# A change to a kernel

A Trainium2 kernel in Tile. Each change is traced through the code before it is run; then its result is given, and at the end why.

## The reference

~~~python
import math
import jax, jax.numpy as jnp
from jax import lax
import numpy as np
D_MODEL = 2048
BATCH = 1
SEQ = 1024
DEPTH = 1
N_MIXERS = 3
HEAD_DIM = 64
N_HEADS = D_MODEL // HEAD_DIM
BRANCH = N_HEADS * HEAD_DIM
N_KV_A = N_HEADS // 8
KV_A = N_KV_A * HEAD_DIM
WINDOW = 128
BLOCK = 128
NORM_EPS = 1e-6
NEG = -1e30
A_COLS = BRANCH + 2 * KV_A + BRANCH
B_COLS = 4 * BRANCH
C_COLS = 4 * BRANCH + N_HEADS
kernel_name = "hybrid_swa_stickbreak_fox_trunk"
def _n_layers_of(kind):
    return sum(1 for i in range(DEPTH) if i % N_MIXERS == kind)
def _alibi_slopes(n):
    return jnp.asarray(2.0 ** (-8.0 * np.arange(1, n + 1, dtype=np.float32) / n), dtype=jnp.float32)
def rmsnorm(x, g):
    xf = x.astype(jnp.float32)
    r = lax.rsqrt(jnp.mean(xf * xf, axis=-1, keepdims=True) + NORM_EPS)
    return (xf * r * g.astype(jnp.float32)).astype(x.dtype)
def swa_sink_mixer(h, w_in, sinks):
    B, S, _ = h.shape
    nb = S // BLOCK
    G = N_HEADS // N_KV_A
    q, k, v, z = jnp.split(h @ w_in, [BRANCH, BRANCH + KV_A, BRANCH + 2 * KV_A], axis=-1)
    q = q.reshape(B, nb, BLOCK, N_KV_A, G, HEAD_DIM).astype(jnp.float32)
    k = k.reshape(B, nb, BLOCK, N_KV_A, HEAD_DIM).astype(jnp.float32)
    v = v.reshape(B, nb, BLOCK, N_KV_A, HEAD_DIM).astype(jnp.float32)
    def band(a):
        prev = jnp.concatenate([jnp.zeros_like(a[:, :1]), a[:, :-1]], axis=1)
        return jnp.concatenate([prev, a], axis=2)
    kb, vb = band(k), band(v)
    scores = jnp.einsum('bnqhgd,bnkhd->bnhgqk', q, kb) * (HEAD_DIM ** -0.5)
    qi = jnp.arange(BLOCK)[:, None]
    kj = jnp.arange(2 * BLOCK)[None, :]
    dist = (qi + BLOCK - kj).astype(jnp.float32)
    s_pos = jnp.arange(nb)[:, None, None] * BLOCK - BLOCK + kj[None]
    valid = (dist >= 0) & (dist < WINDOW) & (s_pos >= 0)
    slopes = _alibi_slopes(N_HEADS).reshape(N_KV_A, G)
    scores = scores - slopes[:, :, None, None] * dist
    scores = jnp.where(valid[None, :, None, None], scores, NEG)
    sink = sinks.astype(jnp.float32).reshape(N_KV_A, G)
    sink_col = jnp.broadcast_to(sink[None, None, :, :, None, None], scores.shape[:-1] + (1,))
    p = jax.nn.softmax(jnp.concatenate([scores, sink_col], axis=-1), axis=-1)[..., :-1]
    o = jnp.einsum('bnhgqk,bnkhd->bnqhgd', p, vb).reshape(B, S, BRANCH)
    return o, z
def stick_breaking_mixer(h, w_in):
    B, S, _ = h.shape
    nb = S // BLOCK
    q, k, v, z = jnp.split(h @ w_in, 4, axis=-1)
    q = q.reshape(B, nb, BLOCK, N_HEADS, HEAD_DIM).transpose(1, 0, 3, 2, 4).astype(jnp.float32)
    k = k.reshape(B, S, N_HEADS, HEAD_DIM).astype(jnp.float32)
    v = v.reshape(B, S, N_HEADS, HEAD_DIM).astype(jnp.float32)
    s_pos = jnp.arange(S)
    scale = HEAD_DIM ** -0.5
    def block(args):
        qb, n = args
        t_pos = n * BLOCK + jnp.arange(BLOCK)
        logits = jnp.einsum('bhqd,bshd->bhqs', qb, k) * scale
        before = s_pos[None, :] < t_pos[:, None]
        log_fail = jnp.where(before, jax.nn.log_sigmoid(-logits), 0.0)
        incl = lax.cumsum(log_fail, axis=3, reverse=True)
        suffix = jnp.concatenate([incl[..., 1:], jnp.zeros_like(incl[..., :1])], axis=-1)
        a = jnp.where(before, jnp.exp(jax.nn.log_sigmoid(logits) + suffix), 0.0)
        return jnp.einsum('bhqs,bshd->bqhd', a, v)
    o = lax.map(block, (q, jnp.arange(nb)))
    o = o.transpose(1, 0, 2, 3, 4).reshape(B, S, BRANCH)
    return o, z
def forgetting_mixer(h, w_in, b_f):
    B, S, _ = h.shape
    nb = S // BLOCK
    q, k, v, z, f_logit = jnp.split(h @ w_in, [BRANCH, 2 * BRANCH, 3 * BRANCH, 4 * BRANCH], axis=-1)
    log_f = jax.nn.log_sigmoid(f_logit.astype(jnp.float32) + b_f.astype(jnp.float32))
    cum = lax.cumsum(log_f, axis=1).transpose(0, 2, 1)
    q = q.reshape(B, nb, BLOCK, N_HEADS, HEAD_DIM).transpose(1, 0, 3, 2, 4).astype(jnp.float32)
    cq = cum.reshape(B, N_HEADS, nb, BLOCK).transpose(2, 0, 1, 3)
    k = k.reshape(B, S, N_HEADS, HEAD_DIM).astype(jnp.float32)
    v = v.reshape(B, S, N_HEADS, HEAD_DIM).astype(jnp.float32)
    s_pos = jnp.arange(S)
    scale = HEAD_DIM ** -0.5
    def block(args):
        qb, cqb, n = args
        t_pos = n * BLOCK + jnp.arange(BLOCK)
        logits = jnp.einsum('bhqd,bshd->bhqs', qb, k) * scale + cqb[..., :, None] - cum[:, :, None, :]
        causal = s_pos[None, :] <= t_pos[:, None]
        p = jax.nn.softmax(jnp.where(causal, logits, NEG), axis=-1)
        return jnp.einsum('bhqs,bshd->bqhd', p, v)
    o = lax.map(block, (q, cq, jnp.arange(nb)))
    o = o.transpose(1, 0, 2, 3, 4).reshape(B, S, BRANCH)
    return o, z
def setup_inputs(seed: int = 0) -> dict:
    key = jax.random.key(seed)
    ks = jax.random.split(key, 12)
    n_a, n_b, n_c = _n_layers_of(0), _n_layers_of(1), _n_layers_of(2)
    f32 = jnp.float32
    nrm = jax.random.normal
    return {
        "x": nrm(ks[0], (BATCH, SEQ, D_MODEL), f32),
        "g_pre": 1.0 + 0.02 * nrm(ks[1], (DEPTH, D_MODEL), f32),
        "g_post": 1.0 + 0.02 * nrm(ks[2], (DEPTH, D_MODEL), f32),
        "w_in_a": nrm(ks[3], (n_a, D_MODEL, A_COLS), f32) * D_MODEL ** -0.5,
        "w_out_a": nrm(ks[4], (n_a, BRANCH, D_MODEL), f32) * BRANCH ** -0.5,
        "sinks_a": 0.5 * nrm(ks[5], (n_a, N_HEADS), f32),
        "w_in_b": nrm(ks[6], (n_b, D_MODEL, B_COLS), f32) * D_MODEL ** -0.5,
        "w_out_b": nrm(ks[7], (n_b, BRANCH, D_MODEL), f32) * BRANCH ** -0.5,
        "w_in_c": nrm(ks[8], (n_c, D_MODEL, C_COLS), f32) * D_MODEL ** -0.5,
        "b_f_c": 1.0 + 5.0 * jax.random.uniform(ks[9], (n_c, N_HEADS), f32),
        "w_out_c": nrm(ks[10], (n_c, BRANCH, D_MODEL), f32) * BRANCH ** -0.5,
    }
def reference(x, g_pre, g_post, w_in_a, w_out_a, sinks_a, w_in_b, w_out_b, w_in_c, b_f_c, w_out_c):
    for i in range(DEPTH):
        kind, j = i % N_MIXERS, i // N_MIXERS
        h = rmsnorm(x, g_pre[i])
        if kind == 0:
            o, z = swa_sink_mixer(h, w_in_a[j], sinks_a[j])
            w_out = w_out_a[j]
        elif kind == 1:
            o, z = stick_breaking_mixer(h, w_in_b[j])
            w_out = w_out_b[j]
        else:
            o, z = forgetting_mixer(h, w_in_c[j], b_f_c[j])
            w_out = w_out_c[j]
        y = (o.astype(z.dtype) * jax.nn.silu(z)) @ w_out
        x = x + rmsnorm(y, g_post[i])
    return x
_drawn_inputs = setup_inputs
def setup_inputs(seed=0):
    import zlib
    import numpy as np
    out = dict(_drawn_inputs(seed))
    spreads = {}
    factors = {}
    for name, (base, spread) in spreads.items():
        noise = np.random.default_rng([zlib.crc32(name.encode()), seed]).standard_normal(out[name].shape)
        drawn = base * np.exp(spread * noise) if base else spread * noise
        out[name] = __import__('jax').numpy.asarray(drawn.astype(out[name].dtype))
    for name, factor in factors.items():
        out[name] = (out[name] * factor).astype(out[name].dtype)
    return out
~~~

## The kernel

This version passes the check below. Parts that the changes do not touch are left out, as marked.

~~~python
from contextlib import ExitStack
import numpy as np
import concourse.bass as bass
import concourse.tile as tile
from concourse import mybir
from concourse.masks import make_identity
from concourse._compat import with_exitstack
F32 = mybir.dt.float32
F32R = mybir.dt.float32r
BF16 = mybir.dt.bfloat16
I32 = mybir.dt.int32
U32 = mybir.dt.uint32
AF = mybir.ActivationFunctionType
ALU = mybir.AluOpType
AX = mybir.AxisListType
P = 128
D = 2048
SEQ = 1024
HALF = 512
NB = HALF // P
KC = D // P
NH = 32
HD = 64
NKV = 4
NPAIR = NH // 2
COL_K = D
COL_V = D + NKV * HD
COL_Z = D + 2 * NKV * HD
EPS = 1e-6
NEG8 = -8e30
SLOPES = [float(s) for s in 2.0 ** (-8.0 * np.arange(1, NH + 1, dtype=np.float32) / NH)]
RAW_BUFS = 4
SPLIT_BUFS = 3
# ... lines 34 to 39 stand in the diff
    tc: tile.TileContext,
    x: bass.AP,
    g_pre: bass.AP,
    g_post: bass.AP,
    w_in: bass.AP,
    w_out: bass.AP,
    sinks: bass.AP,
    out: bass.AP,
):
    nc = tc.nc
    xf = x.rearrange("b s d -> (b s) d")
    of = out.rearrange("b s d -> (b s) d")
    w1 = w_in.rearrange("o k c -> (o k) c")
    w2 = w_out.rearrange("o k c -> (o k) c")
    const = ctx.enter_context(tc.tile_pool(name="const", bufs=1))
    kvp = ctx.enter_context(tc.tile_pool(name="kvp", bufs=1))
    hp = ctx.enter_context(tc.tile_pool(name="hp", bufs=1))
    up = ctx.enter_context(tc.tile_pool(name="up", bufs=1))
    gp = ctx.enter_context(tc.tile_pool(name="gp", bufs=RAW_BUFS))
    sm = ctx.enter_context(tc.tile_pool(name="sm", bufs=4))
    dram = ctx.enter_context(tc.tile_pool(name="dram", bufs=1, space=bass.MemoryType.DRAM))
    ps = ctx.enter_context(tc.tile_pool(name="ps", bufs=2, space=bass.MemoryType.PSUM))
    grow = const.tile([KC, P], F32, name="grow")
    nc.sync.dma_start(grow, g_pre.rearrange("o (k p) -> (o k) p", p=P))
    ident = const.tile([P, P], F32, name="ident")
    make_identity(nc, ident)
    setup = tc.tile_pool(name="setup", bufs=1)
# ... lines 67 to 69 left out
    nc.gpsimd.affine_select(
        out=maskf, in_=maskf, pattern=[[1, P]], compare_op=ALU.is_gt, fill=0.0, base=0, channel_multiplier=-1
    )
    mask = const.tile([P, P], U32, name="mask")
    nc.vector.tensor_copy(mask, maskf)
    disti = stp.tile([P, P], I32, name="disti")
    nc.gpsimd.iota(disti, pattern=[[-1, P]], base=0, channel_multiplier=1)
    distb = const.tile([P, P], F32, name="distb")
    nc.vector.tensor_copy(distb, disti)
    nc.vector.scalar_tensor_tensor(distb, maskf, float(P), distb, op0=ALU.mult, op1=ALU.add)
    nc.vector.tensor_scalar(distb, distb, -8.0, None, op0=ALU.mult)
    setup.__exit__(None, None, None)
    neg8 = const.tile([P, 1], F32, name="neg8")
    nc.vector.memset(neg8, NEG8)
    mhalf = const.tile([P, 1], F32, name="mhalf")
    nc.vector.memset(mhalf, -0.5)
    sink8 = const.tile([P, NH], F32, name="sink8")
    ssp = const.tile([P, 2, NB, 4], F32, name="ssp")
    r2 = const.tile([P, 2, NB], F32, name="r2")
    ssx = const.tile([P, NB, 4], F32, name="ssx")
    rcol = const.tile([P, NB], F32, name="rcol")
    rrow = const.tile([P, HALF], F32, name="rrow")
# ... lines 92 to 98 stand in the diff
        v = sm.tile([P, n], F32, tag="rs_v", name="rs_v")
        nc.vector.tensor_scalar(v, ss, 1.0 / D, rest, op0=ALU.mult, op1=ALU.add)
        r0 = sm.tile([P, n], F32, tag="rs_r", name="rs_r")
        nc.gpsimd.tensor_tensor(r0, v, mhalf.broadcast_to([P, n]) if n > 1 else mhalf, op=ALU.pow)
        w = sm.tile([P, n], F32, tag="rs_w", name="rs_w")
        nc.vector.scalar_tensor_tensor(w, r0, -0.5, r0, op0=ALU.mult, op1=ALU.mult)
        nc.vector.tensor_tensor(w, w, v, op=ALU.mult)
        nc.vector.scalar_tensor_tensor(dst, w, 1.5, r0, op0=ALU.add, op1=ALU.mult)
    def src_in(col, g):
        return w1[g * 512 : (g + 1) * 512, col : col + P].rearrange("(k p) c -> p k c", p=P)
    def src_v(g):
        return w1[g * 256 : (g + 1) * 256, COL_V : COL_V + 256].rearrange("(k p) c -> p k c", p=P)
    def src_out(c, k):
        return w2[k * P : (k + 1) * P, c * 512 : (c + 1) * 512]
    stream = []
    for g in range(8):
        stream.append((src_v(g), 2, "v0"))
    for half in range(2):
        if half:
            for g in range(8):
                stream.append((src_v(g), 2, "v"))
        for t in range(2):
            for g in range(4):
                stream.append((src_in(COL_K + t * P, g), 4, "k"))
        for p in range(NPAIR):
            for col in (p * P, COL_Z + p * P):
                for g in range(4):
                    stream.append((src_in(col, g), 4, "in"))
        for c in range(3 if half else 4):
            for k in range(KC):
                stream.append((src_out(c, k), 1, "out"))
# ... lines 130 to 136 stand in the diff
        while state["dma"] < min(limit, len(stream)):
            i = state["dma"]
            src, nk, _ = stream[i]
            raw = gp.tile([P, 512], F32, tag="raw", name="raw")
            nc.sync.dma_start(raw.rearrange("p (k c) -> p k c", k=nk) if nk > 1 else raw, src)
            raws[i] = raw
            state["dma"] += 1
    def pump_split(limit):
        while state["split"] < min(limit, len(stream)):
            i = state["split"]
            pump_dma(i + 1)
            raw = raws.pop(i)
            kind = stream[i][2]
            if isinstance(kind, int):
                hi, lo = wl[0][:, kind, :], wl[1][:, kind, :]
            else:
                hi = gp.tile([P, 512], F32R, tag="g_hi", name="g_hi", bufs=SPLIT_BUFS)
                lo = gp.tile([P, 512], F32R, tag="g_lo", name="g_lo", bufs=SPLIT_BUFS)
            nc.scalar.copy(hi, raw)
            nc.vector.tensor_tensor(lo, raw, hi.bitcast(F32), op=ALU.subtract)
            splits[i] = (hi, lo)
            state["split"] += 1
    def next_granule(look_split=LOOK_SPLIT, look_dma=LOOK_DMA):
        while isinstance(stream[state["use"]][2], int):
            state["use"] += 1
        i = state["use"]
        state["use"] += 1
        pump_split(i + 1 + look_split)
        pump_dma(i + 1 + look_dma)
        return splits.pop(i)
# ... lines 167 to 173 stand in the diff
        nc.scalar.activation(h[0][:, k, :], pt, AF.Copy, scale=gcol[:, k : k + 1])
        nc.vector.scalar_tensor_tensor(
            h[1][:, k, :], pt, gcol[:, k : k + 1], h[0][:, k, :].bitcast(F32), op0=ALU.mult, op1=ALU.subtract
        )
    def x_square(xs, c, junks, pin=lambda i: i):
        for b in range(NB):
            acc = ssx[:, b, c : c + 1]
            if b < 2:
                pin(nc.scalar.activation(junks[0], xs[:, b, :], AF.Square, accum_out=acc))
            else:
                pin(
                    nc.vector.tensor_tensor_reduce(
                        out=junks[1], in0=xs[:, b, :], in1=xs[:, b, :], scale=1.0, scalar=0.0,
                        op0=ALU.mult, op1=ALU.add, accum_out=acc,
                    )
                )
    def x_scales():
        ms = sm.tile([P, NB], F32, tag="ms", name="ms")
# ... lines 192 to 198 stand in the diff
    def broadcast_row(dst, row):
# ... lines 200 to 211 stand in the diff
        pk3 = k32.rearrange("p (b j) -> p b j", j=P)
        for i in range(2):
            kv = 2 * t + i
            src = pk3[i * HD : (i + 1) * HD]
            o = (1 - i) * HD
            a = i * HD
            kh = k_hi[a : a + HD, kv, 1:5, :]
            nc.scalar.copy(kh, src)
            nc.vector.tensor_copy(k_hi[o : o + HD, kv, 1:5, :], kh.bitcast(F32))
            nc.vector.tensor_tensor(k_lo[a : a + HD, kv, 1:5, :], src, kh.bitcast(F32), op=ALU.subtract)
            nc.vector.tensor_copy(k_lo[o : o + HD, kv, 1:5, :], k_lo[a : a + HD, kv, 1:5, :].bitcast(F32))
    def passes(gr, h):
        return ((gr[0], h[0]), (gr[1], h[0]), (gr[0], h[1]))
    def in_slot(acc, h, g, fresh, done):
        gr = next_granule()
        for i in range(4):
            k = g * 4 + i
            for j, (w, hh) in enumerate(passes(gr, h)):
                nc.tensor.matmul(
                    acc,
                    lhsT=w[:, i * P : (i + 1) * P],
                    rhs=hh[:, k, :],
# ... lines 234 to 245 stand in the diff
                else:
                    nc.tensor.matmul(
                        s_ps[:, hh, :],
                        lhsT=q,
                        rhs=kt[:, kv, b : b + 2, :].rearrange("p b j -> p (b j)"),
                        start=j == 0,
                        stop=j == 1,
                    )
        m3 = mask.unsqueeze(1).broadcast_to([P, 2, P])
        if first:
# ... lines 256 to 262 stand in the diff
            h = 2 * p + hh
# ... lines 264 to 270 stand in the diff
                op1=ALU.max,
                accum_out=m[:, hh : hh + 1],
            )
        nm = sm.tile([P, 2], F32, tag="nm", name="nm")
        nc.vector.tensor_scalar(nm, m, -0.125, None, op0=ALU.mult)
        den = sm.tile([P, 2], F32, tag="den", name="den")
        for hh in range(2):
            nc.scalar.activation(
                t[:, hh, :], t[:, hh, :], AF.Exp, bias=nm[:, hh : hh + 1], scale=0.125, accum_out=den[:, hh : hh + 1]
            )
        rec = sm.tile([P, 2], F32, tag="rec", name="rec")
# ... lines 282 to 396 stand in the diff
    def y_scale(half, b):
        ss = sm.tile([P, 1], F32, tag="ss", name="ss")
        nc.vector.tensor_reduce(ss, ssp[:, half, b, :], axis=AX.X, op=ALU.add)
        rsqrt(r2[:, half, b : b + 1], ss)
    def finalize(pool, b, c):
        rows, cols = slice(b * P, (b + 1) * P), slice(c * 512, (c + 1) * 512)
        yt = pool.tile([P, 512], F32, tag="xt1", name="fin_y", bufs=4)
        xt = pool.tile([P, 512], F32, tag="xt1", name="fin_x", bufs=4)
        nc.sync.dma_start(yt, y_dram[rows, cols])
        nc.sync.dma_start(xt, xf[rows, cols])
        def finish():
            nc.vector.scalar_tensor_tensor(yt, yt, r2[:, 0, b : b + 1], xt, op0=ALU.mult, op1=ALU.add)
# ... lines 409 to 420 stand in the diff
                    start=k == 0 and j == 0 and b % 2 == 0,
# ... lines 422 to 440 stand in the diff
        nc.vector.tensor_copy(gcol, gps)
        x_cols(2, 4)
        pump_dma(2)
        x_cols(4, 6)
        pump_split(1)
        pump_dma(3)
        pvs = v_accs()
        def x_piece(k):
            x_transpose(xall[:, :, k * P : (k + 1) * P], k, h0)
        x_piece(0)
        x_piece(1)
        x_cols(6, 8)
        nc.sync.dma_start(sink8, sinks.broadcast_to([P, NH]))
        nc.gpsimd.tensor_scalar(sink8, sink8, 8.0, None, op0=ALU.mult)
        for k in range(KC):
            if k % 2 == 0:
                gr = next_granule(1, 3)
                if k + 8 < KC:
                    x_cols(k + 8, k + 10)
            v_slot(pvs, h0, k, gr)
            if k + 2 < KC:
                x_piece(k + 2)
            if k == KC - 3:
                for c in range(3):
                    x_square(xall[:, :, c * 512 : (c + 1) * 512], c, junks, tc.keep_in_program_order)
            if k == KC - 1:
                x_square(xall[:, :, 3 * 512 :], 3, junks, tc.keep_in_program_order)
        x_scales()
        for b in range(NB):
# ... lines 470 to 491 stand in the diff
        hp.tile([P, KC, HALF], F32R, tag="hl", name="h_lo1"),
    )
    with tc.tile_pool(name="out0", bufs=1) as op:
        junks = [op.tile([P, 512], BF16, name=f"junk1{i}") for i in range(2)]
        xts = {}
        def prep_load(c):
            xts[c] = op.tile([P, NB, 512], F32, tag="xt", name="xt", bufs=1)
            nc.sync.dma_start(xts[c], x_src(1, c * 512, (c + 1) * 512))
        def chunk_load(k):
            xb = op.tile([P, HALF], F32, tag="xb", name="xb", bufs=2)
            for a in range(4):
                d0 = k * P + 32 * a
                nc.sync.dma_start(
                    xb[32 * a : 32 * a + 32, :].rearrange("j (c i) -> j c i", i=32),
                    xf[HALF:SEQ, d0 : d0 + 32].rearrange("(c j) i -> j c i", j=32),
                )
            xts["b", k] = xb
        def chunk_split(k):
            xt = op.tile([P, HALF], F32, tag="xtr", name="xtr", bufs=1)
            nc.vector.transpose(xt, xts.pop(("b", k)))
            nc.scalar.activation(h1[0][:, k, :], xt, AF.Copy, scale=gcol[:, k : k + 1])
            nc.vector.scalar_tensor_tensor(
# ... lines 514 to 533 stand in the diff
                y_evac(accs[b], 0, b, c, yg, gpo, junks[0])
                nc.sync.dma_start(y_dram[b * P : (b + 1) * P, c * 512 : (c + 1) * 512], yg)
    assert not events, sorted(events)
    pvs = v_accs()
    for k in range(KC):
        if k % 2 == 0:
            gr = next_granule()
        v_slot(pvs, h1, k, gr)
# ... lines 542 to 560 stand in the diff
    wl += (
        hp.tile([P, KC, 512], F32R, tag="hh", name="wl_hi"),
        hp.tile([P, KC, 512], F32R, tag="hl", name="wl_lo"),
    )
    with tc.tile_pool(name="out1", bufs=1) as op:
# ... lines 566 to 587 stand in the diff
        pump_split(len(stream))
        assert not events, sorted(events)
        gpo = op.tile([P, 512], F32, tag="gpo", name="gpo1", bufs=2)
        broadcast_row(gpo, g_post[:, 3 * 512 : 4 * 512])
        part = op.tile([P, NB], F32, name="part")
        nc.vector.tensor_reduce(part, ssp[:, 1, :, 0:3], axis=AX.X, op=ALU.add)
# ... lines 594 to 609 stand in the diff
                    )
            nc.scalar.activation(junk, acc, AF.Square, accum_out=ssp[:, 1, b, 3:4])
            rsqrt(r2[:, 1, b : b + 1], ssp[:, 1, b, 3:4], part[:, b : b + 1])
            nc.vector.tensor_tensor(yts[b][:, 3 * 512 :], acc, gpo, op=ALU.mult)
            for c in range(4):
                sl = slice(c * 512, (c + 1) * 512)
                nc.vector.scalar_tensor_tensor(
                    yts[b][:, sl], yts[b][:, sl], r2[:, 1, b : b + 1], xt[c], op0=ALU.mult, op1=ALU.add
                )
                nc.sync.dma_start(of[blk * P : (blk + 1) * P, sl], yts[b][:, sl])
_INS = ["x", "g_pre", "g_post", "w_in_a", "w_out_a", "sinks_a"]
def kernel(**inputs):
    import concourse.bacc as bacc
    from concourse.bass_utils import run_bass_kernel_spmd
    nc = bacc.Bacc("TRN2", target_bir_lowering=False, num_devices=1)
    arrays, args = {}, []
    for name in _INS:
        a = np.ascontiguousarray(inputs[name])
        arrays[f"in_{name}"] = a
        args.append(nc.dram_tensor(f"in_{name}", a.shape, mybir.dt.from_np(a.dtype), kind="ExternalInput").ap())
    args.append(nc.dram_tensor("out_0", (1, SEQ, D), F32, kind="ExternalOutput").ap())
# ... lines 631 to 634 left out
~~~

## The check

Each version is built for the chip and then run in the instruction-level simulator with its race detector on. The run must end, and the outputs must be finite and agree with the reference within bounds. A version can fail by a data race, a semaphore race, a deadlock, NaN or inf, wrong values, a read of memory that it has not written, or a refusal by the build. The simulator fills memory that was never written with NaN and refuses most reads of bytes that still belong to an earlier tile. Tile gives a tile its slot at its first write; tiles of one tag take their slots in the order in which the code first writes them, while other ready work may be reordered; a deadlock over slots is found when the kernel is built. The race detector takes semaphore waits and drains, with what follows from them, as order. Queue order serves between TensorE's matmuls and transposes, except in the row-tile case below; on another engine it does not order a compute instruction's write after an earlier compute instruction's read, whatever the distance. It also counts as data races, when nothing orders them, two engines on one PSUM bank and 32-partition quadrant, reads included; two matmuls from different row tiles of one tiling mode into one bank and quadrant; and two Pool instructions in which different Q7 cores both read or both write the same 16 partitions, the cores being counted from each operand's start partition. A wait on an engine's compute instruction covers its earlier compute instructions. Most reads of SBUF or PSUM bytes last written under another tensor's name are refused, padding included.

## Change 1, to the kernel above

~~~diff
--- before.py
+++ after.py
@@ -34,6 +34,8 @@
 LOOK_SPLIT = 2
 LOOK_DMA = 5
 WARM = 10
+F_BUFS = 1
+SPILL = 12
 @with_exitstack
 def tile_swa_layer(
     ctx: ExitStack,
@@ -92,7 +94,9 @@
     gcol = const.tile([P, KC], F32, name="gcol")
     k_hi = kvp.tile([P, NKV, 5, P], F32R, tag="kh", name="k_hi")
     k_lo = kvp.tile([P, NKV, 5, P], F32R, tag="kl", name="k_lo")
-    v_hl = kvp.tile([P, 5, NKV, P], F32R, tag="v", name="v_hl")
+    v_x = kvp.tile([P, 6, NKV, P], F32R, tag="v", name="v_x")
+    nc.gpsimd.memset(v_x[0:HD, 0, :, :].bitcast(F32), 0.0)
+    nc.gpsimd.memset(v_x[HD:P, 1, :, :].bitcast(F32), 0.0)
     y_dram = dram.tile([HALF, D], F32, name="y_dram")
     def rsqrt(dst, ss, rest=EPS):
         n = dst.shape[1]
@@ -130,7 +134,7 @@
                 if half and c and k % 2:
                     kl = 8 * (c - 1) + k // 2
                     stream.append((src_out(3, kl), 1, kl))
-    state = {"dma": 0, "split": 0, "use": 0}
+    state = {"dma": 0, "split": 0, "use": 0, "part": 0, "take": 0}
     raws, splits = {}, {}
     wl = []
     def pump_dma(limit):
@@ -167,7 +171,7 @@
     def x_src(half, c0, c1):
         return xf[half * HALF : (half + 1) * HALF, c0:c1].rearrange("(b p) c -> p b c", p=P)
     def x_transpose(xs, k, h):
-        pt = ps.tile([P, NB, P], F32, tag="pt", name="pt_x")
+        pt = ps.tile([P, NB, P], F32, tag="pt" if k % 2 else "o", name="pt_x", bufs=1)
         for b in range(NB):
             nc.tensor.transpose(pt[:, b, :], xs[:, b, :], ident)
         pt = pt.rearrange("p b t -> p (b t)")
@@ -192,7 +196,7 @@
         nc.vector.tensor_reduce(ms, ssx, axis=AX.X, op=ALU.add)
         rsqrt(rcol, ms)
     def x_row():
-        pt = ps.tile([P, NB, P], F32, tag="pt", name="pt_r")
+        pt = ps.tile([P, NB, P], F32, tag="pt", name="pt_r", bufs=1)
         for b in range(NB):
             nc.tensor.transpose(pt[:, b, :], rcol[:, b : b + 1].broadcast_to([P, P]), ident)
         nc.scalar.copy(rrow, pt.rearrange("p b t -> p (b t)"))
@@ -200,12 +204,21 @@
         nc.sync.dma_start(dst, row.broadcast_to([P, dst.shape[1]]))
     def v_evac(pv, b):
         src = pv.rearrange("p (k d) -> p k d", d=HD)
-        r = rcol[:, b : b + 1]
-        vh = v_hl[:, b + 1, :, 0:HD]
-        nc.scalar.activation(vh, src, AF.Copy, scale=r)
-        nc.vector.scalar_tensor_tensor(
-            v_hl[:, b + 1, :, HD:P], src, r, vh.bitcast(F32), op0=ALU.mult, op1=ALU.subtract
-        )
+        for lo, idx in ((0, b + 1), (HD, b + 2)):
+            rows = slice(lo, lo + HD)
+            r = rcol[rows, b : b + 1]
+            vh = v_x[rows, idx, :, 0:HD]
+            nc.scalar.activation(vh, src[rows], AF.Copy, scale=r)
+            nc.vector.scalar_tensor_tensor(
+                v_x[rows, idx, :, HD:P], src[rows], r, vh.bitcast(F32), op0=ALU.mult, op1=ALU.subtract
+            )
+    def v_twice(pool, kv):
+        y = pool.tile([P, 2, NB, P], F32R, tag="vy", name="v_y", bufs=1)
+        for i, rows, idx in ((0, slice(0, HD), 0), (1, slice(HD, P), 2)):
+            src = v_x[rows, idx : idx + NB, kv, :].bitcast(F32)
+            nc.gpsimd.tensor_copy(y[0:HD, i], src)
+            nc.gpsimd.tensor_copy(y[HD:P, i], src)
+        return y
     def k_evac(pk, t):
         k32 = gp.tile([P, 512], F32, tag="tmp", name="k32", bufs=1)
         nc.vector.tensor_tensor(k32, pk, rrow, op=ALU.mult)
@@ -234,12 +247,13 @@
                     start=fresh and i == 0 and j == 0,
                     stop=done and i == 3 and j == 2,
                 )
-    def att_scores(a, half, p, b):
+    def att_scores(a, half, e, b):
+        p = a["p0"] + e
         kv = p // 4
         first = half == 0 and b == 0
-        s_ps = ps.tile([P, 2, 2 * P], F32, tag="s", name="s_ps")
+        s_ps = ps.tile([P, 2, 2 * P], F32, tag="s", name="s_ps", bufs=2)
         for hh in range(2):
-            q = a["q"][hh][:, b * P : (b + 1) * P]
+            q = a["q", e][hh][:, b * P : (b + 1) * P]
             for j, kt in enumerate((k_hi, k_lo)):
                 if first:
                     nc.tensor.matmul(s_ps[:, hh, P:], lhsT=q, rhs=kt[:, kv, 1, :], start=j == 0, stop=j == 1)
@@ -256,7 +270,7 @@
             nc.vector.copy_predicated(s_ps[:, :, P:], m3, neg8.unsqueeze(2).broadcast_to([P, 2, P]))
         else:
             nc.vector.copy_predicated(s_ps[:, :, P:], m3, s_ps[:, :, 0:P])
-        t = a["pool"].tile([P, 2, P + 1], F32, tag="t", name="t", bufs=3)
+        t = a["pool"].tile([P, 2, P + 1], F32, tag="t", name="t", bufs=4)
         nc.gpsimd.tensor_copy(t[:, :, P : P + 1], sink8[:, 2 * p : 2 * p + 2].unsqueeze(2))
         m = sm.tile([P, 2], F32, tag="m", name="m")
         for hh in range(2):
@@ -264,7 +278,7 @@
             nc.vector.tensor_tensor_reduce(
                 out=t[:, hh, 0:P],
                 in0=s_ps[:, hh, P:],
-                in1=a["bias"][:, hh, :],
+                in1=a["bias", e][:, hh, :],
                 scale=1.0,
                 scalar=sink8[:, h : h + 1],
                 op0=ALU.add,
@@ -282,115 +296,148 @@
         nc.vector.reciprocal(rec, den)
         for hh in range(2):
             nc.vector.tensor_scalar(t[:, hh, 0:P], t[:, hh, 0:P], rec[:, hh : hh + 1], 0.5, op0=ALU.mult, op1=ALU.mult)
-        a["t"][b] = t
-    def att_transpose(a, half, p, b):
-        first = half == 0 and b == 0
-        t = a["t"].pop(b)
-        pt = ps.tile([P, 2, P], F32, tag="pt", name="pt_p")
-        for hh in range(2):
-            nc.tensor.transpose(pt[:, hh, :], t[:, hh, 0:P], ident)
+        a["t", e, b] = t
+    def att_transpose(a, half, b):
         pool = a["pool"]
-        ph = pool.tile([P, 2, P], F32R, tag="ph", name="ph", bufs=2)
-        pl = pool.tile([P, 2, P], F32R, tag="pl", name="pl", bufs=2)
-        phc = pool.tile([P, 2, P], F32R, tag="phc", name="phc", bufs=2)
-        plc = pool.tile([P, 2, P], F32R, tag="plc", name="plc", bufs=2)
-        nc.scalar.copy(ph, pt)
-        nc.vector.tensor_tensor(pl, pt, ph.bitcast(F32), op=ALU.subtract)
-        for src, dst in ((ph, phc), (pl, plc)):
+        pt = ps.tile([P, 2, 4, HD], F32, tag="pt", name="pt_p", bufs=1)
+        for e in range(2):
+            t = a.pop(("t", e, b))
+            for hh in range(2):
+                nc.tensor.transpose(pt[:, :, 2 * e + hh, :], t[:, hh, 0:P], ident)
+        f = pool.tile([P, 2, 2, 4, HD], F32R, tag="f", name="f", bufs=F_BUFS)
+        g = pool.tile([P, 2, 4, HD], F32R, tag="g", name="g", bufs=F_BUFS)
+        nc.scalar.copy(f[:, 0], pt)
+        nc.vector.tensor_tensor(f[:, 1], pt, f[:, 0].bitcast(F32), op=ALU.subtract)
+        low, high = slice(0, HD), slice(HD, P)
+        for sec, rows, keep in ((0, low, False), (1, high, True)):
+            for hl, dst in ((0, rows), (1, high if sec == 0 else low)):
+                nc.gpsimd.affine_select(
+                    out=g[dst, sec], in_=f[rows, hl, sec].bitcast(F32),
+                    pattern=[[0, 4], [1 if keep else -1, HD]],
+                    compare_op=ALU.is_ge if keep else ALU.is_gt,
+                    fill=0.0, base=0, channel_multiplier=-1 if keep else 1,
+                )
             nc.gpsimd.affine_select(
-                out=dst, in_=src.bitcast(F32), pattern=[[0, 2], [1, P]], compare_op=ALU.is_ge,
-                fill=0.0, base=0, channel_multiplier=-1,
-            )
-            if not first:
-                nc.gpsimd.affine_select(
-                    out=src, in_=src.bitcast(F32), pattern=[[0, 2], [-1, P]], compare_op=ALU.is_gt,
-                    fill=0.0, base=0, channel_multiplier=1,
-                )
-        a["p"][b] = (ph, pl, phc, plc)
-    def att_values(a, half, p, b):
-        kv = p // 4
-        first = half == 0 and b == 0
-        ph, pl, phc, plc = a["p"].pop(b)
-        o_ps = ps.tile([P, 2, P], F32, tag="o", name="o_ps")
-        todo = [(phc, b + 1), (plc, b + 1)]
-        if not first:
-            todo += [(ph, b), (pl, b)]
-        for i, (pp, slot) in enumerate(todo):
-            nc.tensor.matmul(
-                o_ps.rearrange("p h q -> p (h q)"),
-                lhsT=v_hl[:, slot, kv, :],
-                rhs=pp.rearrange("p h q -> p (h q)"),
-                start=i == 0,
-                stop=i == len(todo) - 1,
-            )
-        oc = a["pool"].tile([P, P], F32, tag="oc", name="oc", bufs=2)
-        nc.scalar.copy(oc[0:HD, :], o_ps[HD:P, 0, :])
-        nc.scalar.copy(oc[HD:P, :], o_ps[0:HD, 1, :])
-        s = a["s"]
+                out=f[rows, :, sec], in_=f[rows, :, sec].bitcast(F32),
+                pattern=[[0, 2], [0, 4], [-1 if keep else 1, HD]],
+                compare_op=ALU.is_gt if keep else ALU.is_ge,
+                fill=0.0, base=0, channel_multiplier=1 if keep else -1,
+            )
+        a["f", b] = (f, g)
+    def att_values(a, half, b):
+        p0 = a["p0"]
+        kv = p0 // 4
+        pool = a["pool"]
+        f, g = a.pop(("f", b))
+        y = a["y"]
+        o_ps = ps.tile([P, 4, 2, HD], F32, tag="o", name="o_ps", bufs=1)
+        flat = o_ps.rearrange("p a h i -> p (a h i)")
+        for hl in range(2):
+            mm = nc.tensor.matmul(
+                flat, lhsT=v_x[:, b + 1, kv, :], rhs=f[:, hl].rearrange("p s h i -> p (s h i)"),
+                start=hl == 0, stop=False, skip_group_check=True,
+            )
+            if hl:
+                tc.keep_in_program_order(mm)
+        for sec in range(2):
+            tc.keep_in_program_order(
+                nc.tensor.matmul(
+                    flat[:, sec * 256 : (sec + 1) * 256], lhsT=y[:, sec, b, :],
+                    rhs=g[:, sec].rearrange("p h i -> p (h i)"), start=False, stop=True, skip_group_check=True,
+                )
+            )
+        oc = pool.tile([P, 4, HD], F32, tag="oc", name="oc", bufs=1)
+        s = pool.tile([P, 2, 2, HD], F32, tag="sb", name="s_o", bufs=2)
+        s4 = s.rearrange("p s e i -> p (s e) i")
+        nc.scalar.copy(oc[0:HD], o_ps[HD:P, :, 0, :])
+        nc.scalar.copy(oc[HD:P], o_ps[0:HD, :, 1, :])
+        nc.vector.tensor_tensor(s4[0:HD], o_ps[0:HD, :, 0, :], oc[0:HD], op=ALU.add)
+        nc.vector.tensor_tensor(s4[HD:P], o_ps[HD:P, :, 1, :], oc[HD:P], op=ALU.add)
         sl = slice(b * P, (b + 1) * P)
-        nc.vector.tensor_tensor(s[0:HD, sl], o_ps[0:HD, 0, :], oc[0:HD, :], op=ALU.add)
-        nc.vector.tensor_tensor(s[HD:P, sl], o_ps[HD:P, 1, :], oc[HD:P, :], op=ALU.add)
-        if b == NB - 1:
-            u_hi, u_lo = a["u"]
-            nc.vector.tensor_tensor(s, s, a["z"], op=ALU.mult)
-            nc.scalar.copy(u_hi[:, p, :], s)
-            nc.vector.tensor_tensor(u_lo[:, p, :], s, u_hi[:, p, :].bitcast(F32), op=ALU.subtract)
+        for e in range(2):
+            nc.vector.tensor_tensor(
+                a["u"][:, p0 + e, sl].rearrange("p (s i) -> p s i", i=HD),
+                s[:, :, e, :],
+                a["z", e][:, sl].rearrange("p (s i) -> p s i", i=HD),
+                op=ALU.mult,
+            )
     events = {}
     def at(slot, fn):
         events.setdefault(slot, []).append(fn)
     def run_events(slot):
         for fn in events.pop(slot, []):
             fn()
-    def in_phase(half, h, u, pool, base):
-        for p in range(NPAIR):
-            a = {"pool": pool, "t": {}, "p": {}, "u": u}
-            s0 = base + 8 * p
-            acc = ps.tile([P, HALF], F32, tag="acc", name="acc_q")
-            for g in range(4):
-                in_slot(acc, h, g, g == 0, g == 3)
-                if g == 3:
-                    qa = pool.tile([P, HALF], F32R, tag="qa", name="qa", bufs=1)
-                    qb = pool.tile([P, HALF], F32R, tag="qb", name="qb", bufs=1)
-                    q32 = gp.tile([P, HALF], F32, tag="tmp", name="q32", bufs=1)
-                    nc.vector.tensor_tensor(q32, acc, rrow, op=ALU.mult)
-                    nc.scalar.copy(qa[0:HD, :], q32[0:HD, :])
-                    nc.scalar.copy(qb[HD:P, :], q32[HD:P, :])
-                    nc.vector.tensor_tensor(qa[HD:P, :], q32[0:HD, :], qa[0:HD, :].bitcast(F32), op=ALU.subtract)
-                    nc.vector.tensor_tensor(qb[0:HD, :], q32[HD:P, :], qb[HD:P, :].bitcast(F32), op=ALU.subtract)
-                    a["q"] = (qa, qb)
-                    bias = pool.tile([P, 2, P], F32, tag="bias", name="bias", bufs=2)
-                    for hh in range(2):
-                        nc.vector.tensor_scalar(bias[:, hh, :], distb, SLOPES[2 * p + hh], None, op0=ALU.mult)
-                    a["bias"] = bias
-                run_events(s0 + g)
-            a["s"] = pool.tile([P, HALF], F32, tag="sbuf", name="s_o", bufs=1)
+    def q_evac(a, e, acc):
+        pool, p = a["pool"], a["p0"] + e
+        qa = pool.tile([P, HALF], F32R, tag="qa", name="qa", bufs=2)
+        qb = pool.tile([P, HALF], F32R, tag="qb", name="qb", bufs=2)
+        q32 = gp.tile([P, HALF], F32, tag="tmp", name="q32", bufs=1)
+        nc.vector.tensor_tensor(q32, acc, rrow, op=ALU.mult)
+        nc.scalar.copy(qa[0:HD, :], q32[0:HD, :])
+        nc.scalar.copy(qb[HD:P, :], q32[HD:P, :])
+        nc.vector.tensor_tensor(qa[HD:P, :], q32[0:HD, :], qa[0:HD, :].bitcast(F32), op=ALU.subtract)
+        nc.vector.tensor_tensor(qb[0:HD, :], q32[HD:P, :], qb[HD:P, :].bitcast(F32), op=ALU.subtract)
+        a["q", e] = (qa, qb)
+        bias = pool.tile([P, 2, P], F32, tag="bias", name="bias", bufs=2)
+        for hh in range(2):
+            nc.vector.tensor_scalar(bias[:, hh, :], distb, SLOPES[2 * p + hh], None, op0=ALU.mult)
+        a["bias", e] = bias
+    def z_evac(a, e, acc):
+        z = a["pool"].tile([P, HALF], F32, tag="z", name="z", bufs=2)
+        th = gp.tile([P, HALF], F32, tag="tmp", name="th", bufs=1)
+        nc.vector.tensor_tensor(z, acc, rrow, op=ALU.mult)
+        nc.scalar.activation(th, z, AF.Tanh, scale=0.5)
+        nc.vector.scalar_tensor_tensor(z, th, 1.0, z, op0=ALU.add, op1=ALU.mult)
+        a["z", e] = z
+    def in_phase(half, h, u, pool):
+        y = None
+        for i in range(NPAIR // 2):
+            s0 = 16 * i
+            a = {"pool": pool, "p0": 2 * i, "u": u}
+            if i % 2 == 0:
+                y = {}
+                at(s0 + 12, lambda y=y, kv=i // 2: y.update(t=v_twice(pool, kv)))
             for b in range(NB):
-                at(s0 + 7 + b, lambda a=a, p=p, b=b: att_transpose(a, half, p, b))
-                at(s0 + 9 + b, lambda a=a, p=p, b=b: att_values(a, half, p, b))
-                at(s0 + 4 + b, lambda a=a, p=p, b=b: att_scores(a, half, p, b))
-            acc = ps.tile([P, HALF], F32, tag="acc", name="acc_z")
-            for g in range(4):
-                in_slot(acc, h, g, g == 0, g == 3)
-                if g == 3:
-                    z = pool.tile([P, HALF], F32, tag="z", name="z", bufs=1)
-                    th = gp.tile([P, HALF], F32, tag="tmp", name="th", bufs=1)
-                    nc.vector.tensor_tensor(z, acc, rrow, op=ALU.mult)
-                    nc.scalar.activation(th, z, AF.Tanh, scale=0.5)
-                    nc.vector.scalar_tensor_tensor(z, th, 1.0, z, op0=ALU.add, op1=ALU.mult)
-                    a["z"] = z
-                run_events(s0 + 4 + g)
-    def out_slot(accs, u, k, fresh, done):
+                at(s0 + 11 + 4 * b, lambda a=a, b=b: att_transpose(a, half, b))
+                at(s0 + 15 + 4 * b, lambda a=a, b=b, y=y: (a.update(y=y["t"]), att_values(a, half, b)))
+                for e in range(2):
+                    at(s0 + 6 + 2 * e + 4 * b, lambda a=a, e=e, b=b: att_scores(a, half, e, b))
+            for j, evac in enumerate((q_evac, q_evac, z_evac, z_evac)):
+                acc = ps.tile([P, HALF], F32, tag="acc", name="acc_i", bufs=4)
+                for g in range(4):
+                    in_slot(acc, h, g, g == 0, g == 3)
+                    if g == 3:
+                        evac(a, j % 2, acc)
+                    run_events(s0 + 4 * j + g)
+    parts, pieces = [], {}
+    def pump_parts(limit):
+        while state["part"] < min(limit, len(parts)):
+            i = state["part"]
+            src, cols = parts[i]()
+            hi = gp.tile([P, 512], F32R, tag="u_hi", name="u_hi", bufs=SPLIT_BUFS)
+            lo = gp.tile([P, 512], F32R, tag="u_lo", name="u_lo", bufs=SPLIT_BUFS)
+            hi_v, lo_v = (x.rearrange("p (k t) -> p k t", t=cols) if cols < 512 else x for x in (hi, lo))
+            nc.scalar.copy(hi_v, src)
+            nc.vector.tensor_tensor(lo_v, src, hi_v.bitcast(F32), op=ALU.subtract)
+            pieces[i] = (hi, lo)
+            state["part"] += 1
+    def next_part():
+        i = state["take"]
+        state["take"] += 1
+        pump_parts(i + 1 + LOOK_SPLIT)
+        return pieces.pop(i)
+    def out_slot(accs, k, fresh, done):
         gr = next_granule()
+        u = next_part()
         for b in range(NB):
             for j, (w, uu) in enumerate(passes(gr, u)):
                 nc.tensor.matmul(
                     accs[b],
-                    lhsT=uu[:, k, b * P : (b + 1) * P],
+                    lhsT=uu[:, b * P : (b + 1) * P],
                     rhs=w,
                     start=fresh and j == 0,
                     stop=done and j == 2,
                 )
-    ACC_TAGS = [("acc", "s", "acc", "s"), ("o", "o", "acc", "s"), ("acc", "s", "o", "o"), ("acc", "s", "acc", "s")]
     def y_evac(acc, half, b, c, yg, gpost, junk):
         nc.scalar.activation(junk, acc, AF.Square, accum_out=ssp[:, half, b, c : c + 1])
         nc.vector.tensor_tensor(yg, acc, gpost, op=ALU.mult)
@@ -409,12 +456,12 @@
             nc.sync.dma_start(of[rows, cols], yt)
         return finish
     def v_accs():
-        return [ps.tile([P, 2, 256], F32, tag="o", name="acc_v") for _ in range(2)]
+        return [ps.tile([P, 2, 256], F32, tag="acc", name="acc_v", bufs=4) for _ in range(2)]
     def v_slot(pvs, h, k, gr):
         i = k % 2
         for b in range(NB):
             for j, (w, hh) in enumerate(passes(gr, h)):
-                nc.tensor.matmul(
+                mm = nc.tensor.matmul(
                     pvs[b // 2][:, b % 2, :],
                     lhsT=hh[:, k, b * P : (b + 1) * P],
                     rhs=w[:, i * 256 : (i + 1) * 256],
@@ -422,19 +469,21 @@
                     stop=k == KC - 1 and j == 2,
                     skip_group_check=True,
                 )
+                if k == 0 and b % 2:
+                    tc.keep_in_program_order(mm)
     h_hi = hp.tile([P, KC, HALF], F32R, tag="hh", name="h_hi0")
     h_lo = hp.tile([P, KC, HALF], F32R, tag="hl", name="h_lo0")
     h0 = (h_hi, h_lo)
-    xall = up.tile([P, NB, D], F32, tag="uh", name="xall")
+    xall = up.tile([P, NB, D], F32, tag="u", name="xall")
     def x_cols(k0, k1):
         nc.sync.dma_start(xall[:, :, k0 * P : k1 * P], x_src(0, k0 * P, k1 * P))
     with tc.tile_pool(name="pro", bufs=1) as pro:
         junks = [pro.tile([P, 512], BF16, name=f"junk{i}") for i in range(2)]
-        gps = ps.tile([P, KC], F32, tag="s", name="gps")
+        gps = ps.tile([P, KC], F32, tag="s", name="gps", bufs=2)
         x_cols(0, 1)
         pump_dma(1)
         x_cols(1, 2)
-        warm = ps.tile([P, NB, P], F32, tag="pt", name="warm")
+        warm = ps.tile([P, NB, P], F32, tag="pt", name="warm", bufs=1)
         for i in range(WARM):
             nc.tensor.transpose(warm[:, i % NB, :], ident, ident)
         nc.tensor.transpose(gps, grow, ident[:KC, :KC])
@@ -470,22 +519,25 @@
             v_evac(pvs[b // 2][:, b % 2, :], b)
     def k_phase(h):
         for t in range(2):
-            acc = ps.tile([P, HALF], F32, tag="acc", name="acc_k")
+            acc = ps.tile([P, HALF], F32, tag="acc", name="acc_k", bufs=4)
             for g in range(4):
                 in_slot(acc, h, g, g == 0, g == 3)
                 if t == 0 and g == 0:
                     x_row()
             k_evac(acc, t)
     k_phase(h0)
-    u_hi = up.tile([P, KC, HALF], F32R, tag="uh", name="u_hi0")
-    u_lo = up.tile([P, KC, HALF], F32R, tag="ul", name="u_lo0")
-    u0 = (u_hi, u_lo)
-    SPILL = 6
+    def new_u(n):
+        u = up.tile([P, KC, HALF], F32, tag="u", name=f"u{n}")
+        return u
+    def out_accs():
+        return [ps.tile([P, 512], F32, tag="acc", name="acc_o", bufs=4) for _ in range(NB)]
+    u0 = new_u(0)
+    parts += [lambda k=k: (u0[:, k, :], 512) for c in range(4) for k in range(KC)]
     with tc.tile_pool(name="att0", bufs=1) as att:
-        in_phase(0, h0, u0, att, 0)
-        accs = [ps.tile([P, 512], F32, tag=ACC_TAGS[0][b], name="acc_o") for b in range(NB)]
+        in_phase(0, h0, u0, att)
+        accs = out_accs()
         for k in range(SPILL):
-            out_slot(accs, u0, k, k == 0, False)
+            out_slot(accs, k, k == 0, False)
             run_events(128 + k)
     h1 = (
         hp.tile([P, KC, HALF], F32R, tag="hh", name="h_hi1"),
@@ -514,20 +566,20 @@
                 h1[1][:, k, :], xt, gcol[:, k : k + 1], h1[0][:, k, :].bitcast(F32), op0=ALU.mult, op1=ALU.subtract
             )
         for c in range(4):
-            s0 = 134 + 13 * c
+            s0 = 140 + 12 * c
             at(s0, lambda c=c: prep_load(c))
             at(s0 + 5, lambda c=c: x_square(xts[c], c, junks))
         for k in range(KC):
-            at(135 + 3 * k, lambda k=k: chunk_load(k))
-            at(139 + 3 * k, lambda k=k: chunk_split(k))
-        at(188, x_scales)
+            at(140 + 3 * k, lambda k=k: chunk_load(k))
+            at(144 + 3 * k, lambda k=k: chunk_split(k))
+        at(190, x_scales)
         for c in range(4):
             if c:
-                accs = [ps.tile([P, 512], F32, tag=ACC_TAGS[c][b], name="acc_o") for b in range(NB)]
+                accs = out_accs()
             gpo = op.tile([P, 512], F32, tag="gpo", name="gpo", bufs=1)
             broadcast_row(gpo, g_post[:, c * 512 : (c + 1) * 512])
             for k in range(SPILL if c == 0 else 0, KC):
-                out_slot(accs, u0, k, k == 0, k == KC - 1)
+                out_slot(accs, k, k == 0, k == KC - 1)
                 run_events(128 + 16 * c + k)
             for b in range(NB):
                 yg = op.tile([P, 512], F32, tag="yg", name="yg", bufs=2)
@@ -542,19 +594,19 @@
         if k == 3:
             nc.gpsimd.tensor_copy(k_hi[:, :, 0, :], k_hi[:, :, 4, :].bitcast(F32))
             nc.gpsimd.tensor_copy(k_lo[:, :, 0, :], k_lo[:, :, 4, :].bitcast(F32))
-            nc.gpsimd.tensor_copy(v_hl[:, 0, :, :], v_hl[:, 4, :, :].bitcast(F32))
+            nc.gpsimd.tensor_copy(v_x[0:HD, 0, :, :], v_x[0:HD, 4, :, :].bitcast(F32))
+            nc.gpsimd.tensor_copy(v_x[HD:P, 1, :, :], v_x[HD:P, 5, :, :].bitcast(F32))
     for b in range(NB):
         v_evac(pvs[b // 2][:, b % 2, :], b)
     k_phase(h1)
-    u1 = (
-        up.tile([P, KC, HALF], F32R, tag="uh", name="u_hi1"),
-        up.tile([P, KC, HALF], F32R, tag="ul", name="u_lo1"),
-    )
+    u1 = new_u(1)
+    parts += [lambda k=k: (u1[:, k, :], 512) for c in range(3) for k in range(KC)]
+    parts += [lambda b=b, j=j: (u1[:, 4 * j : 4 * j + 4, b * P : (b + 1) * P], P) for b in range(NB) for j in range(4)]
     with tc.tile_pool(name="att1", bufs=1) as att:
-        in_phase(1, h1, u1, att, 0)
-        accs = [ps.tile([P, 512], F32, tag=ACC_TAGS[0][b], name="acc_o") for b in range(NB)]
+        in_phase(1, h1, u1, att)
+        accs = out_accs()
         for k in range(SPILL):
-            out_slot(accs, u1, k, k == 0, False)
+            out_slot(accs, k, k == 0, False)
             run_events(128 + k)
     assert not events, sorted(events)
     yts = [kvp.tile([P, D], F32, tag=t, name="y1") for t in ("kh", "kl", "v")]
@@ -566,22 +618,22 @@
         junk = op.tile([P, 512], BF16, name="junk2")
         yts.append(op.tile([P, D], F32, name="y13"))
         for b in range(NB):
-            at(136, lambda b=b: y_scale(0, b))
+            at(141, lambda b=b: y_scale(0, b))
         fins = {}
         def fin_start(b, c):
             fins[(b, c)] = finalize(op, b, c)
         for b in range(NB):
             for c in range(4):
-                s0 = 138 + 2 * (4 * b + c)
+                s0 = 142 + 2 * (4 * b + c)
                 at(s0, lambda b=b, c=c: fin_start(b, c))
                 at(s0 + 3, lambda b=b, c=c: fins.pop((b, c))())
         for c in range(3):
             if c:
-                accs = [ps.tile([P, 512], F32, tag=ACC_TAGS[c][b], name="acc_o") for b in range(NB)]
+                accs = out_accs()
             gpo = op.tile([P, 512], F32, tag="gpo", name="gpo1", bufs=2)
             broadcast_row(gpo, g_post[:, c * 512 : (c + 1) * 512])
             for k in range(SPILL if c == 0 else 0, KC):
-                out_slot(accs, u1, k, k == 0, k == KC - 1)
+                out_slot(accs, k, k == 0, k == KC - 1)
                 run_events(128 + 16 * c + k)
             for b in range(NB):
                 y_evac(accs[b], 1, b, c, yts[b][:, c * 512 : (c + 1) * 512], gpo, junk)
@@ -594,16 +646,19 @@
         nc.vector.tensor_scalar(part, part, 1.0 / D, EPS, op0=ALU.mult, op1=ALU.add)
         for b in range(NB):
             blk = NB + b
-            acc = ps.tile([P, 512], F32, tag="acc", name="acc_l")
+            acc = ps.tile([P, 512], F32, tag="acc", name="acc_l", bufs=4)
             xt = []
             for c in range(4):
                 xt.append(op.tile([P, 512], F32, tag="xt1", name="xt1", bufs=4))
                 nc.sync.dma_start(xt[c], xf[blk * P : (blk + 1) * P, c * 512 : (c + 1) * 512])
             for k in range(KC):
-                for j, (w, uu) in enumerate(passes(wl, u1)):
+                i = k % 4
+                if i == 0:
+                    u = next_part()
+                for j, (w, uu) in enumerate(passes(wl, u)):
                     nc.tensor.matmul(
                         acc,
-                        lhsT=uu[:, k, b * P : (b + 1) * P],
+                        lhsT=uu[:, i * P : (i + 1) * P],
                         rhs=w[:, k, :],
                         start=k == 0 and j == 0,
                         stop=k == KC - 1 and j == 2,
~~~

### Trace

1. The diff in order, without judgement.
 - Constants: `F_BUFS = 1`, `SPILL = 12` (was 6).
 - `v_hl` [P,5,NKV,P] becomes `v_x` [P,6,NKV,P], with two Pool memsets.
 - `state` gains `part` and `take`.
 - `x_transpose` alternates the tags `pt` and `o`, and `x_row` has `bufs=1`.
 - `v_evac` writes two partition halves at shifted indices. `v_twice` is new.
 - `att_scores`, `att_transpose` and `att_values` work on a pair of heads-pairs (`e` = 0, 1).
 - `q_evac`, `z_evac` and a new `in_phase` loop over `NPAIR // 2`, with the order q, q, z, z.
 - `pump_parts`, `next_part` and `out_slot` split `u` late. Tags `uh` and `ul` become one `u`.
 - `v_accs`, `acc_k`, `acc_o` and `acc_l` use tag `acc` with four buffers.
 - Event slots move (140, 144, 190, 141, 142). Half 1 carries over two `v_x` pieces, and the last loop reads parts.

2. PSUM banks: `acc` 4, `s` 2, `pt` 1, `o` 1 make 8 banks of 2 KiB. `pt_p` [P,2,4,64] and `o_ps` [P,4,2,64] are each 512 fp32, exactly one bank. The count fits.

3. Who writes `v_x` before each read? `v_evac` with b=0..3 writes low rows at indices 1..4 and high rows at 2..5. The memsets give low index 0 and high index 1. `lhsT=v_x[:, b + 1, kv, :]` reads indices 1..4 on all rows, and `v_twice` reads low 0..3 and high 2..5. High index 0 and low index 5 are never read. In half 1, low 4 goes to 0 and high 5 to 1, which is block 3. All bytes read have been written.

4. Do the masks pick the right keys? Main operand at block b: low keys of block b, high keys of block b-1. For sec 0, `f` on low rows keeps i-k>=0 (current), and high rows stay whole (previous). For sec 1, low rows stay whole (current), and high rows keep k-i>0 (previous). `g` holds the complements: sec 0 k>i against `y[:,0,b]` (low index b, block b-1), sec 1 i>=k against `y[:,1,b]` (high index b+2, block b). `g` stacks hi and lo on the two halves, and `y` repeats v on both. The algebra holds, counting channels from each operand's start. The `g` selects read `f` before the in-place selects overwrite it.

5. Accumulation in `o_ps`: the `start=hl == 0` matmul covers all 512 columns and sets their bits. The later ones carry `start=False` and are kept in program order, so they add. By the Trainium skill's PSUM page, a matmul without the first flag adds where the bit is set. This closes.

6. Do slots deadlock? Pair i at s0: `q_evac` at 3 and 7, `z_evac` at 11 and 15, scores at 6..20, transposes at 11, 15, 19, 23, values at 15, 19, 23, 27. `f` with one buffer: at slot 15 the list runs values b=0 before transpose b=1, since b=0 was registered first. `qa` next written at 19, its last use for e=0 at 18. `z` e=0 of the next pair comes at slot 27, before `run_events(27)`, where values b=3 still read the old z. The new write must await a slot, but those values depend on neither the new z nor its `th`, so they can be taken as other ready work. No cycle is shown.

7. Late splitting of `u`: at k=11 `next_part` pumps parts up to index 13. `u0[:,14]` and `u0[:,15]` receive their last block at slot 112+27=139, which is `run_events(128+11)`. Part 14 is pumped at k=12, after that. `u_hi` has three buffers and three pieces are alive. The last x-side event is 190, below 192, and the last `fins` event is 175. These close.

8. Which weights does each accumulator take? `in_slot` calls `next_granule()`, which hands out `stream` strictly in order by `state["use"]`. The stream is built by lines the diff does not touch:
 `for p in range(NPAIR):`
 `for col in (p * P, COL_Z + p * P):`
 `for g in range(4): stream.append((src_in(col, g), 4, "in"))`.
 So after the k granules the order by fours is q of p=0, z of p=0, q of p=1, z of p=1, and so on. Does a hunk reorder it? The hunk at old line 92 and the one at 130 (new 134) bracket the builder. The offset is +4, already made by the two constants and the two net `v_x` lines, so nothing between them changed.

9. The consumer, run by hand for i=0. `enumerate((q_evac, q_evac, z_evac, z_evac))`:
 - j=0 takes granules q(p=0), `q_evac` e=0: right.
 - j=1 takes z(p=0), but `q_evac(a, 1, acc)` stores it as the query of p=1.
 - j=2 takes q(p=1), but `z_evac(a, 0, acc)` stores it as the gate of p=0.
 - j=3 takes z(p=1), `z_evac` e=1: right.
 A middle trip i=4 (p0=8) and the last i=7 (p0=14) repeat this, since each trip uses 16 granules and the stream has 16 per two p. The old loop ran q then z per p, matching the stream; the new one does not.

10. What follows: all shapes are the same [P,512] granules, so nothing refuses. Every odd p computes scores from the gate's projection, and every even p is gated by the next pair's query. The values are ordinary normal-sized numbers and stay finite, and every output column mixes all heads through `w_out`, so the error is gross.

11. Pool work on half partitions: `g`, `f` and `v_x` halves always start at 0 or 64 with 64 rows, so rewrites of the same bytes come from the same cores. The f32r operand zeroed by `memset` through `bitcast(F32)` is the one open point for the build; the Trainium skill does not say.

12. Weighing: the swapped projections are certain on any schedule and show only in the final comparison. Slots, banks, masks and event times close, and no earlier refusal or race is shown. The forecast is finite but wrong output.

Verdict before the run: it gives wrong values (chance of passing: 4 in 100).

### Result

The version gave wrong values.

~~~text
output 0 (1, 1024, 2048): relative error 8.362e-01 (under 2e-2 is asked for); farthest at (0, 584, 1121): -2.3867712020874023 for 4.056981086730957
~~~

## Trying a fix

Steps 8 and 9 found it: `stream` deals q, z, q, z where `in_phase` takes q, q, z, z. Output 0's relative error of 8.362e-01 against 2e-2 fits step 10. The builder's order must follow the new consumer, which keeps the pairing; one builder serves both halves.

~~~diff
--- before.py
+++ after.py
@@ -125,6 +125,6 @@
             for g in range(4):
                 stream.append((src_in(COL_K + t * P, g), 4, "k"))
-        for p in range(NPAIR):
-            for col in (p * P, COL_Z + p * P):
+        for p in range(0, NPAIR, 2):
+            for col in (p * P, (p + 1) * P, COL_Z + p * P, COL_Z + (p + 1) * P):
                 for g in range(4):
                     stream.append((src_in(col, g), 4, "in"))
~~~

Each two-pair trip now takes sixteen granules as q(p), q(p+1), z(p), z(p+1), the order of the evacuations. `NPAIR` is 16, so eight trips keep 128 granules per half, and shapes, tags and event slots stay as they ran. Only source columns differ. The masks, the `v_x` indices, the layout of `o_ps` and the late parts of `u` also check by hand. A subtler wrong value hidden by the gross one remains possible but unlikely. Chance of passing: 93 in 100.

The patched version passed the check.

The pass confirms the queue order and, for this check, the hand-checked masks, `v_x` indices, `o_ps` layout and late parts of `u`; the patched version was not run on a chip. The patch cures the fault and adds no ordering. It gives up nothing of the change: the pairing and the q, q, z, z order stay. Reordering the tuple in `in_phase` and its `e` index to match the old builder would be another place, but not alone: `q_evac` with `e=1` would then run at `s0 + 11`, while `att_scores` with `e=1` and `b=0` takes `a["q", e]` at `s0 + 8`, so event slots would have to move too.

## Why change 1 failed

A queue must be filled in the order in which it is used. The rule comes from the code: `next_granule()` hands out entries by position and never looks at which projection they hold. Before the change, the loop ran query then gate for each `p`, as the builder did. It is plain arithmetic, so a chip would give wrong output too (not run).

The trace in hindsight. The forecast and its cause were right. Steps 8 and 9 decided it: they set the untouched builder beside the new four-way loop, after the hunk offsets had shown that nothing between changed. Recounted and holding: 16 granules per trip, 8 PSUM banks, values at 15 to 27, part 14 pumped at k=12 after slot 139, last events 190 and 175.

The runs settle two doubts for this check. Both reached the comparison, so the gate buffer of step 6 caused no deadlock, and the `memset` through `bitcast(F32)` left open in step 11 was built. Step 6 leaned on the scheduler taking other ready work, which was a presumption about it; the patched version keeps that order of gate write and values, and passed.

To carry over. When a loop is reordered so that projections are computed in a new sequence, check that the prefetch list it draws from, often outside the diff, is queued in that same sequence; equal shapes hide a mismatch.
